# Two modulated transformer layers: three attention mixers and a gated feed-forward

A Trainium2 kernel in Tile, and a series of changes to it. Each change is traced through the code, then its result is given.

For each of two layers the kernel runs a gated linear attention scan, sliding-window attention and neighbourhood attention over 1024 image and 256 context tokens, then an output projection and a gated feed-forward whose gate and up products use a seven-product block scheme. Fp32 operands are split into a high and a low F32R part and multiplied as three TensorE products that accumulate in PSUM; VectorE, ScalarE and GpSimd form norms, activations and sums, and DRAM tiles carry results between phases. Python generators such as `chain`, `proj` and `rest` are interleaved by `merge`, so the order in which they are advanced is the order of the code. Tiles come from tagged pools with a fixed number of slots, given out in the order of first writes, and tracked reads and writes of each tile order the engines and the DMAs. The modulation vectors live in `modT[l]`, 48 columns per layer, computed beside other work before the lines that use them.

## The inputs

The reference program's inputs, by name, type and shape:

~~~text
x: float32 [1, 1024, 1024]
c: float32 [1, 1024]
ctx: float32 [1, 256, 1024]
c_ctx: float32 [1024]
w_mod: float32 [2, 1024, 6144]
b_mod: float32 [2, 6144]
norm_mix: float32 [2, 1024]
norm_ffn: float32 [2, 1024]
w_in: float32 [2, 1024, 2848]
gla_wa2_f: float32 [2, 16, 256]
gla_ba_f: float32 [2, 256]
gla_wa2_b: float32 [2, 16, 256]
gla_ba_b: float32 [2, 256]
gla_norm: float32 [2, 256]
na_rpb: float32 [2, 6, 15, 31]
swa_sink: float32 [2, 6]
w_out: float32 [2, 1024, 1024]
w_gate: float32 [2, 1024, 2816]
w_up: float32 [2, 1024, 2816]
w_down: float32 [2, 2816, 1024]
final_norm: float32 [1024]
~~~

## The kernel

This version passes the check below. Parts that the changes do not touch are left out, as marked.

~~~python
import math
from contextlib import ExitStack
import numpy as np
import concourse.bass as bass
import concourse.tile as tile
from concourse import mybir
from concourse.masks import make_identity
from concourse._compat import with_exitstack
F32 = mybir.dt.float32
F32R = mybir.dt.float32r
I32 = mybir.dt.int32
AF = mybir.ActivationFunctionType
ALU = mybir.AluOpType
AX = mybir.AxisListType
PSUM = bass.MemoryType.PSUM
DRAM = bass.MemoryType.DRAM
D = 1024
KD = 8
T = 1024
C = 256
N = T + C
DEPTH = 2
FF = 2816
NF = FF // 128
EPS = 1e-6
BIG = 1e30
B0, B1, BC = (0, 512), (512, 512), (1024, 256)
KR = (4, 16)
RP_H, RP_W = 23, 63
# ... lines 30 to 76 left out
def hybrid_layers(ctx: ExitStack, tc: tile.TileContext, A, K, out):
    nc = tc.nc
    V, S, G, PE, SY = nc.vector, nc.scalar, nc.gpsimd, nc.tensor, nc.sync
    cst = ctx.enter_context(tc.tile_pool(name="cst", bufs=1))
    big = ctx.enter_context(tc.tile_pool(name="big", bufs=1))
    wp = ctx.enter_context(tc.tile_pool(name="wp", bufs=1))
    wk = ctx.enter_context(tc.tile_pool(name="wk", bufs=1))
    sm = ctx.enter_context(tc.tile_pool(name="sm", bufs=8))
    ps = ctx.enter_context(tc.tile_pool(name="ps", bufs=1, space=PSUM))
    dr = ctx.enter_context(tc.tile_pool(name="dr", bufs=1, space=DRAM))
    uid = [0]
    def nm(s):
        uid[0] += 1
        return f"{s}_{uid[0]}"
    def t_h(s, dt=F32R):
        return big.tile([128, N], dt, tag="h", name=nm(s), bufs=16)
    def t_s(s, dt=F32):
        return big.tile([128, N], dt, tag="s5", name=nm(s), bufs=9)
    def t_w2(s, shape=(128, 512), dt=F32):
        return wk.tile(list(shape), dt, tag="w2", name=nm(s), bufs=6)
    def t_ev(s):
        return wk.tile([128, 512], F32, tag="ev", name=nm(s), bufs=3)
    def t_rt(s):
        return wk.tile([128, 112], F32, tag="rt", name=nm(s), bufs=2)
    def t_p(s):
        return wk.tile([128, 640], F32, tag="p5", name=nm(s), bufs=4)
    def p_a(s):
        return ps.tile([128, 512], F32, tag="pa", name=nm(s), bufs=2)
    def p_b(s):
        return ps.tile([128, 512], F32, tag="pb", name=nm(s), bufs=3)
    def p_c(s):
        return ps.tile([128, 512], F32, tag="pc", name=nm(s), bufs=3)
    turn = [0]
    def either(f, g, s):
        turn[0] ^= 1
        return (f if turn[0] else g)(s)
    def small(s, w=1):
        return sm.tile([128, w], F32, tag=f"s{w}", name=nm(s), bufs=7)
    ident = cst.tile([128, 128], F32, name="ident")
    make_identity(nc, ident)
    ones = cst.tile([128, 1], F32, name="ones")
    G.memset(ones, 1.0)
    mhalf = cst.tile([128, 1], F32, name="mhalf")
# ... lines 120 to 132 left out
    pv = cst.tile([128, 64], F32, name="pv")
    bmT = cst.tile([128, 96], F32, name="bmT")
# ... lines 135 to 137 left out
    sT = cst.tile([128, KD, 32], F32, name="sT")
# ... lines 139 to 142 left out
    swam = cst.tile([128, 384], F32, name="swam")
    bones = cst.tile([128, 2], F32, name="bones")
    tri = cst.tile([128, 2, 128], F32, name="tri")
    zsel = cst.tile([112, 2], F32, name="zsel")
# ... lines 147 to 151 left out
    modT = [cst.tile([128, 2, 48], F32, name=f"modT{l}") for l in range(DEPTH)]
    av = [cst.tile([128, 2, 2, 8], F32, name=f"av{l}") for l in range(DEPTH)]
    fq = cst.tile([128, 40], F32, name="fq")
    wz = [None] * DEPTH
    nsink = [cst.tile([128, 6], F32, name=f"nsink{l}") for l in range(DEPTH)]
    qsc = cst.tile([128, 1], F32, name="qsc")
    G.memset(qsc[0:64], -0.125)
    G.memset(qsc[64:128], 1.0)
    xD = [dr.tile([128, KD, N], F32, name=f"xD{l}") for l in range(DEPTH)]
    xmD = [dr.tile([128, N], F32, name=f"xmD{k}") for k in range(KD)]
    aD = [dr.tile([128, N], F32, name=f"aD{f}") for f in range(NF)]
    yD = [[dr.tile([D, n], F32, name=f"yD{l}_{o}") for (o, n) in (B0, B1, BC)] for l in range(DEPTH)]
    vswD = [dr.tile([N, 128], F32, name=f"vswD{l}") for l in range(DEPTH)]
    vcD = [dr.tile([C, 384], F32, name=f"vcD{l}") for l in range(DEPTH)]
    vD = [dr.tile([T, 384], F32, name=f"vD{l}") for l in range(DEPTH)]
    naD = [[dr.tile([2, 128, N], F32, name=f"naD{l}_{i}") for i in range(6)] for l in range(DEPTH)]
    swD = [[dr.tile([2, 128, N], F32, name=f"swD{l}_{i}") for i in range(4)] for l in range(DEPTH)]
    sgD = [[dr.tile([128, N], F32, name=f"sgD{l}_{i}") for i in range(2)] for l in range(DEPTH)]
    laD = [[dr.tile([128, N], F32, name=f"laD{l}_{i}") for i in range(4)] for l in range(DEPTH)]
    rpD = [dr.tile([6, RP_H, RP_W], F32, name=f"rpD{l}") for l in range(DEPTH)]
    def t_raw(name, shape, dt=F32):
        return wp.tile(shape, dt, tag="wr", name=nm(name), bufs=2)
    def run(gen):
        for _ in gen:
            pass
    def merge(a, b, na, nb, drain=True):
        live = [True, True]
        while live[0] or (drain and live[1]):
            for i, (g, n) in enumerate(((a, na), (b, nb))):
                for _ in range(n):
                    if live[i]:
                        try:
                            r = next(g)
                        except StopIteration:
                            live[i] = False
                            break
                        yield r
    def seq(*gens):
        for g in gens:
            yield from g
    def split(raw, name, shape, engine=V):
        h = wp.tile(shape, F32R, tag="wx", name=nm(name + "h"), bufs=8)
        S.activation(h, raw, AF.Copy)
        l = wp.tile(shape, F32R, tag="wx", name=nm(name + "l"), bufs=8)
# ... lines 196 to 216 left out
    def rev(t, off, dims):
        return bass.AP(tensor=t.tensor, offset=t.offset + off, ap=[list(t.ap[0])] + dims)
# ... lines 219 to 246 left out
    def modulation(l, u0, u1, alloc, bank):
        def fetch(i):
            u, q = u0 + i // 4, i % 4
            if u == u1:
                return None
            rv = alloc().rearrange("p (k f) -> p k f", k=2)
            G.dma_start(rv, A["w_mod"][l, 256 * q:256 * q + 256, 512 * u:512 * u + 512]
                        .rearrange("(k p) f -> p k f", p=128))
            return rv
        ahead = fetch(0)
        yield
        for u in range(u0, u1):
            mac = wk.tile([128, 128], F32, tag="mac", name=nm("mac"), bufs=1)
            for q in range(4):
                rv, ahead = ahead, fetch(4 * (u - u0) + q + 1)
                acc = bank("mod")
                for k in range(2):
                    for j in range(4):
                        PE.matmul(acc[32 * j:32 * j + 32, 0:128], sT[:, 2 * q + k, :], rv[:, k, 128 * j:128 * j + 128],
                                  start=(k == 0), stop=(k == 1), tile_position=(0, 32 * j))
                if q == 0:
                    V.tensor_copy(mac, acc[:, 0:128])
                else:
                    V.tensor_tensor(mac, mac, acc[:, 0:128], ALU.add)
                yield
            tp = bank("modt")
            PE.transpose(tp[:, 0:128], mac, ident)
            for v in range(2):
                V.tensor_tensor(modT[l][:, v, 4 * u:4 * u + 4],
                                tp[:, 0:128].rearrange("p (j r) -> p j r", r=32)[:, :, v],
                                bmT[:, 48 * l + 4 * u:48 * l + 4 * u + 4], ALU.add)
            if u == 3 or u == 9:
                mod_vectors(l, u // 6)
            yield
# ... lines 281 to 312 left out
    def modulate(l, which, x, rs, k, hh, hl, blk, pool):
        o, n = blk
        v = 1 if o == 1024 else 0
        a = av[l][:, which, v, k:k + 1]
        b = modT[l][:, v, 24 * which + k:24 * which + k + 1]
        hi, lo = hh[k][:, o:o + n], hl[k][:, o:o + n]
        t = t_ev("nt")[:, :n]
        if pool:
            G.tensor_tensor(t, x, rs, ALU.mult)
            S.activation(hi, t, AF.Identity, bias=b, scale=a)
            V.tensor_scalar(t, t, a, b, ALU.mult, ALU.add)
            V.tensor_tensor(lo, t, hi.bitcast(F32), ALU.subtract)
        else:
            V.scalar_tensor_tensor(t, x, a, rs, ALU.mult, ALU.mult)
            S.activation(hi, t, AF.Identity, bias=b)
            V.scalar_tensor_tensor(lo, t, b, hi.bitcast(F32), ALU.add, ALU.subtract)
# ... lines 329 to 350 left out
    def prep(l):
        raw = t_raw("wzr", [112, 4, 128])
        G.memset(raw, 0.0)
        for d, (w2, b2) in enumerate((("gla_wa2_f", "gla_ba_f"), ("gla_wa2_b", "gla_ba_b"))):
            b = 56 * d
            rv = raw.rearrange("r (p d) c -> r d p c", d=2)
            for r in range(3):
                SY.dma_start(rv[b + 16 * r:b + 16 * r + 16, d], A[w2][l].rearrange("r (p c) -> r p c", c=128))
            for r in range(2):
                SY.dma_start(rv[b + 48 + r:b + 49 + r, d],
                             A[b2][l].rearrange("(o p c) -> o p c", o=1, c=128))
        rf = raw.rearrange("r a b -> r (a b)")
        wz[l] = cst.tile([112, 4, 128], F32R, tag="wz", name=nm("wz"))
        hi = t_w2("wzh", (112, 512), F32R)
        V.tensor_copy(hi, rf)
        lo = t_w2("wzl", (112, 512))
        V.tensor_tensor(lo, rf, hi.bitcast(F32), ALU.subtract)
        V.tensor_scalar(lo, lo, zsel[:, 1:2], None, ALU.mult)
        V.scalar_tensor_tensor(wz[l].rearrange("r a b -> r (a b)"), hi.bitcast(F32), zsel[:, 0:1], lo,
                               ALU.mult, ALU.add)
        SY.dma_start(nsink[l], A["swa_sink"][l:l + 1, :].broadcast_to([128, 6]))
        V.tensor_scalar(nsink[l], nsink[l], -1.0, None, ALU.mult)
        z = t_w2("rz", (6, RP_H * 21))
        G.memset(z, 0.0)
        zv = rpD[l].rearrange("h a b -> h (a b)").rearrange("h (t f) -> h t f", t=3)
        for i in range(3):
            SY.dma_start(zv[:, i], z)
        rb = t_w2("rb", (6, 465))
        SY.dma_start(rb, A["na_rpb"][l].rearrange("h a b -> h (a b)"))
        rv = t_w2("rv", (6, 465))
        V.tensor_scalar(rv, rev(rb, 464, [[-1, 465]]), -1.0, None, ALU.mult)
        SY.dma_start(rpD[l][:, 4:19, 16:47], rv.rearrange("h (a b) -> h a b", b=31))
    def gla(l, hh, hl, ctx_out, before, given):
        w_in = A["w_in"][l]
        vt = [t_s("gv"), t_s("gv")]
# ... lines 386 to 454 left out
        def chain():
            state = [[None, None], [None, None]]
            for d, blk, visit in ((0, BC, 0), (1, BC, 1), (0, B0, 0), (1, B1, 0), (0, B1, 1), (1, B0, 1)):
                for p in range(2):
                    state[p][d] = yield from gla_block(l, p, d, blk, visit, qT[p], kT[p], oT[p], vtile,
                                                       state[p][d], ctx_out or blk is not BC)
# ... lines 461 to 491 left out
    def gla_block(l, p, d, blk, visit, qT, kT, oT, vtile, st_in, full):
# ... lines 493 to 534 left out
        sx = wk.tile([128, 7, 64], F32, tag="sx", name=nm("sx"), bufs=2)
        st_out = wk.tile([128, 64], F32, tag="gst", name=nm("gst"), bufs=6)
# ... lines 537 to 556 left out
        first = [True, True]
        def onto(h, c0, n, lhsT, rhs, row):
            PE.matmul(op[64 * h:64 * h + 64, c0:c0 + n], lhsT, rhs, start=first[h], stop=True,
                      tile_position=(row, 64 * h), skip_group_check=True)
            first[h] = False
# ... lines 562 to 602 left out
    def swa_proj(l, hh, hl, ctx_out):
        w_in = A["w_in"][l]
        for g in range(2):
            ws = wtok(w_in, ((2208 + 192 * g, 192), (2592 + 64 * g, 64), (2720 + 64 * g, 64)), (2, 3) if g == 0 else ())
            for o, n in (BC, B0, B1):
                sts = []
                for j in range(n // 128):
                    t = o // 128 + j
                    pt = p_a("swp")
                    c0 = 0
                    if o == 1024 and not ctx_out:
                        c0 = 192
                    proj_tok(ws, hh, hl, t, pt[:, c0:320], c0, 320 - c0)
                    st = t_p("swst")
                    with tc.high_priority(600):
                        tm = t_ev("swtm")
                        S.activation(tm[:, 256:320], pt[:, 256:320], AF.Copy)
                        SY.dma_start(vswD[l][t * 128:(t + 1) * 128, 64 * g:64 * g + 64], tm[:, 256:320])
                        if o < 1024:
                            m4 = tm[:, 0:256].rearrange("p (h a c) -> p h a c", a=2, c=32)
                            rt = t_rt("rt")[:, 0:96]
                            SY.dma_start(rt, K["rope"][:, t, :])
                            V.tensor_tensor(st[:, 0:256].rearrange("p (h c) -> p h c", c=32),
                                            pt[:, 0:256].rearrange("p (h c) -> p h c", c=32),
                                            rt[:, 0:32].unsqueeze(1).to_broadcast([128, 8, 32]), ALU.mult)
                            V.tensor_tensor(m4, rev(pt, 32, [[64, 4], [-32, 2], [1, 32]]),
                                            rt[:, 32:96].rearrange("p (a c) -> p a c", a=2).unsqueeze(1)
                                            .to_broadcast([128, 4, 2, 32]), ALU.mult)
                            G.tensor_tensor(st[:, 0:256], st[:, 0:256], tm[:, 0:256], ALU.add)
                        else:
                            if c0:
                                G.memset(st[:, 128:192], 0.0)
                            V.tensor_copy(st[:, c0:256], pt[:, c0:256])
                    sts.append(st)
                    yield
                for i in range(1 if o == 1024 and not ctx_out else 0, 2):
                    tt = p_a("tab")
                    for j, st in enumerate(sts):
                        PE.transpose(tt[:, j * 128:(j + 1) * 128], st[:, 128 * i:128 * i + 128], ident)
                    with tc.high_priority(600):
                        store_parts(swD[l][2 * g + i], tt, o, n, qsc if i else -0.125)
    def nv_proj(l, hh, hl):
        w_in = A["w_in"][l]
        ws = wtok(w_in, ((1824, 384),), (3,))
        for t in range(10):
            pt = p_a("nvp")
            proj_tok(ws, hh, hl, t, pt, 0, 384)
            ev = t_ev("nvev")
            S.activation(ev[:, :384], pt[:, :384], AF.Copy)
            dst = vD[l][t * 128:(t + 1) * 128, :] if t < 8 else vcD[l][(t - 8) * 128:(t - 7) * 128, :]
            SY.dma_start(dst, ev[:, :384])
            yield
    def nqk_proj(l, hh, hl, ctx_out):
        w_in = A["w_in"][l]
        for p in range(3):
            for qk in range(2):
                w = wcols(w_in, 1056 + 384 * qk + 128 * p)
                for blk in (BC, B0, B1):
                    o, n = blk
                    if blk is BC and qk == 0 and not ctx_out:
                        continue
                    pt = p_a("nqk")
                    proj_T(w, hh, hl, blk, pt)
                    store_parts(naD[l][2 * p + qk], pt, o, n, 1.0 if qk else -0.125, qk == 0 and blk is not BC)
                    yield
# ... lines 668 to 681 left out
    def softmax_pair(nl, emit_loc, emit_ctx, bias, nsk, m, sums):
        sc = p_c("sc")
        pr = [t_p("P") if nsk is not None else wp.tile([128, 640], F32, tag="wx", name=nm("P"), bufs=8)
# ... lines 685 to 697 left out
        for i in range(2):
            P = pr[i][:, 0:nl + 256]
# ... lines 700 to 723 left out
    def pv_pair(pT, nck, vfun, op):
        for c in range(nck):
            for i in range(2):
                o = ((c % 2) * 2 + i) * 128
                line[:] = [PE.matmul(op[64 * i:64 * i + 64], vfun(i, c), pT[c // 2][:, o:o + 128],
                                     start=(c == 0), stop=(c == nck - 1), tile_position=(0, 64 * i))]
    def denominators(mins, sums, nt, nsk=None, grid=False):
        bc = t_w2("bc")
        n = 128 * nt
# ... lines 733 to 760 left out
    def pipeline(tiles):
        late = []
        def step(scores=None):
            if scores is None or len(late) == 2:
                turns, values = late.pop(0)
# ... lines 766 to 777 left out
    def swa_mix(l, ctx_out):
# ... lines 779 to 817 left out
        def tiles():
            for pair in (((0, 0), (0, 1)), ((1, 0), (1, 1)), ((0, 2), (1, 2))):
# ... lines 820 to 822 left out
                for b, grp in enumerate(((0, 1, 2, 3), (4, 5, 6, 7), (8, 9))[:3 if ctx_out else 2]):
                    box = {}
                    for jt, i in enumerate(grp):
                        yield tile(pair, qs, nsk, b, i, jt, len(grp), box)
        return pipeline(tiles())
    CS = (0, 8, 24, 32)
    PAT = (0, 1, 1, 2)
    PCOL = (16, 8, 0)
    def na_mix(l, ctx_out):
# ... lines 832 to 834 left out
        def tile(p, qs, ks, half, n, nt, gms, vw, box):
# ... lines 836 to 841 left out
            def scores():
                if n == 0:
                    box["m"], box["sums"] = small("m", 8), small("sums", 8)
                box[n] = softmax_pair(
                    0 if ctx_tile else 384,
                    lambda j, dst: qk(dst, qs[j], ks[j], qsl, ksl),
                    lambda j, dst: qk(dst, qs[j], ks[j], qsl, lambda x: x[:, T:N]),
                    lambda j: gms[j][:, PAT[n] * 384:(PAT[n] + 1) * 384],
                    None, box["m"][:, 2 * n:2 * n + 2], box["sums"][:, 2 * n:2 * n + 2])
            def vf(a, c):
                if c < 3 and not ctx_tile:
# ... lines 853 to 856 left out
            def turns():
                box[n] = turn_pair(box[n], 2 if ctx_tile else 5, (p_a, p_a, p_b))
                if n == nt - 1:
                    box["ys"] = denominators(box["m"], box["sums"], nt, grid=not ctx_tile)
            def values():
                if n == 0:
# ... lines 863 to 869 left out
        def tiles():
            for p in range(3):
# ... lines 872 to 879 left out
                if ctx_out:
                    box = {}
                    for n in range(2):
                        yield tile(p, qs, ks, 2, n, 2, None, vw, box)
                gts = []
                for i in range(2):
                    gt = t_raw("gt", [128, 16, 48])
                    h = 2 * p + i
                    t = rpD[l]
                    for r in range(8):
                        src = bass.AP(tensor=t.tensor, offset=t.offset + h * RP_H * RP_W + r * RP_W,
                                      ap=[[1, 16], [RP_W, 16], [1, 48]])
                        SY.dma_start(gt[16 * r:16 * r + 16], src)
                    gts.append(gt)
                for half in range(2):
                    gms = []
                    for i in range(2):
# ... lines 897 to 899 left out
                        for pi in range(3):
                            v = gm[:, pi * 384:(pi + 1) * 384].rearrange("p (a b) -> p a b", b=32)
                            G.tensor_tensor(v, v, rev(gts[i], (15 - a0) * 48 + 47 - PCOL[pi], [[-48, 12], [-1, 32]]),
                                            ALU.add)
                        gms.append(gm)
                    box = {}
                    for n in range(4):
                        yield tile(p, qs, ks, half, n, 4, gms, vw, box)
        return pipeline(tiles())
    def out_proj(l, blks):
# ... lines 910 to 912 left out
        for k in range(KD):
            SY.dma_start(x[k][:, :nn], xD[l][:, k, :nn])
        ss, add = square_sums(x, blks)
        with tc.issue_after(exps[0].ins):
            S.preload_act_table(AF.Silu)
        def part(grp):
# ... lines 919 to 924 left out
            for m in range(KD):
                w = wcols(A["w_out"][l], 128 * m)
                for o, n in grp:
                    pt = either(p_a, p_c, "op")
                    proj_T(w, yh, yl, (o, n), pt)
                    v = 1 if o == 1024 else 0
# ... lines 931 to 934 left out
                yield
        run(part(blks[:-1]))
        def norms():
            for blk in blks[:-1]:
# ... lines 939 to 941 left out
                for k in range(KD):
                    xv = x[k][:, blk[0]:blk[0] + blk[1]]
                    if blk == BC:
                        modulate(l, 1, xv, r[:, :C], k, yh, yl, blk, False)
                    else:
                        scaled(l, xv, r, k, yh, yl, blk)
                    yield
        run(merge(part(blks[-1:]), norms(), 1, 2))
        return x, yh, yl, block_rstd(ss, blks[-1])
    def scaled(l, xv, rs, k, hh, hl, blk):
# ... lines 952 to 958 left out
    def t_x(s, dt=F32R):
        return wp.tile([128, 2, 512], dt, tag="wx", name=nm(s), bufs=8)
# ... lines 961 to 963 left out
    def token_sums(l, x, yh, yl, rs, ops, ctx_too):
# ... lines 965 to 969 left out
        db = sm.tile([128, 4], F32, tag="db", name=nm("db"), bufs=1)
# ... lines 971 to 976 left out
        def low(v, b, dst):
            V.scalar_tensor_tensor(dst[1], v, b, dst[0].bitcast(F32), ALU.add, ALU.subtract)
        last = None
        for k in range(4):
            scale(k)
            v11, v12 = half(x[k], 0), half(x[k], 1)
            V.tensor_tensor(v11, v12, v11, ALU.subtract)
        for k in range(4):
            ops["t1"][k] = [half(yh[k], 1), half(yl[k], 1)]
            S.activation(ops["t1"][k][0], half(x[k], 0), AF.Copy)
            last = V.tensor_tensor(ops["t1"][k][1], half(x[k], 0), ops["t1"][k][0].bitcast(F32), ALU.subtract)
        yield
        b2 = [modT[l][:, 0, 28 + k:29 + k] for k in range(4)]
        for k in range(4):
            with tc.issue_after(last.ins):
                scale(k + 4)
            v12, v22 = half(x[k], 1), half(x[k + 4], 1)
# ... lines 994 to 1021 left out
    def gates_seven(l, x, yh, yl, rs, ctx_too):
        order = ("b11", "b21", "t1", "t3", "t2", "b22", "t4")
        jobs = [(f, w) for f in range(0, NF, 2) for w in ("w_gate", "w_up")]
        early = 3 if ctx_too else 4
        ops = {w: [None] * 4 for w in order}
        for k in range(4):
            ops["b11"][k] = [yh[k][:, 0:512], yl[k][:, 0:512]]
            ops["b21"][k] = [yh[k + 4][:, 0:512], yl[k + 4][:, 0:512]]
        def load(f, name, i):
            t = t_raw("wr", [128, KD, 128])
            c0 = 128 * (f + i)
            SY.dma_start(t, A[name][l][:, c0:c0 + 128].rearrange("(k p) f -> p k f", p=128))
# ... lines 1034 to 1040 left out
        def weights():
            for f, name in jobs[:early]:
                a11, a12 = load(f, name, 0)
                yield made(a11)
                yield made(a12)
            for j, (f, name) in enumerate(jobs):
                a11, a12 = load(f, name, 0)
                a21, a22 = load(f, name, 1)
# ... lines 1049 to 1063 left out
        feed = weights()
        ready = [next(feed) for _ in range(3)]
        def take():
            w = ready.pop(0)
            new = next(feed, None)
            if new is not None:
                ready.append(new)
            return [[t.rearrange("p (k f) -> p k f", f=128)[:, k] for t in w] for k in range(4)]
        def product(i, bank, start):
            w, b = take(), ops[order[i]]
            for k in range(4):
                for q, (p, m) in enumerate(((0, 0), (0, 1), (1, 0))):
                    pieces = b[k][m] if isinstance(b[k][m], list) else [b[k][m]]
                    n = 512 // len(pieces)
                    for c, v in enumerate(pieces):
                        PE.matmul(bank[:, n * c:n * c + n], w[k][p], v, start=(start and k == 0 and q == 0),
                                  stop=(k == 3 and q == 2), skip_group_check=not start)
            return w
        def context(w, half, bank):
            for k in range(4):
                for q, (p, y) in enumerate(((0, yh), (0, yl), (1, yh))):
                    PE.matmul(bank[:, 0:C], w[k][p], y[4 * half + k][:, T:N], start=(half == 0 and k == 0 and q == 0),
                              stop=(half == 1 and k == 3 and q == 2))
        def context_done(j, i, bank):
            f = jobs[j][0] + i
            if j % 2 == 0:
                c = wk.tile([128, 7, 64], F32, tag="sx", name=nm("gc"), bufs=2)
                gates[j, "c", i] = c = c.rearrange("p a b -> p (a b)")[:, 0:C]
                S.activation(c, bank[:, 0:C], AF.Silu)
                return
            c = t_ev("uc")[:, 0:C]
            V.tensor_tensor(c, gates.pop((j - 1, "c", i)), bank[:, 0:C], ALU.mult)
            SY.dma_start(aD[f][:, T:N], c)
        gates = {}
        def result(j, i):
            c = t_ev("us") if j % 2 else t_p("gs")[:, 0:512]
            gates[j, i] = c
            return c
        def done(j, i):
            c, f = gates[j, i], jobs[j][0]
            if j % 2 == 0:
                S.activation(c, c, AF.Silu)
                return
            G.tensor_tensor(c, c, gates.pop((j - 1, i)), ALU.mult)
            SY.dma_start(aD[f + i // 2][:, 512 * (i % 2):512 * (i % 2) + 512], c)
            gates.pop((j, i))
# ... lines 1110 to 1114 left out
        def first_products(j, pa, pb):
# ... lines 1116 to 1123 left out
            return pa, pb
        sums = token_sums(l, x, yh, yl, rs, ops, ctx_too)
        held = {}
        for j in range(2):
            held[j] = first_products(j, p_a("q1"), p_b("q2"))
            first_sum(j, *held[j])
            if j == 0:
                next(sums)
        held[2] = first_products(2, p_c("q1"), p_b("q2"))
        next(sums)
        if early == 4:
            held[3] = first_products(3, p_b("q1"), p_b("q2"))
        run(sums)
        for j in range(len(jobs)):
            if j < early:
                pa, pb = held.pop(j)
            else:
                pa, pb = first_products(j, p_a("q1"), p_b("q2"))
            if j not in (0, 1):
                first_sum(j, pa, pb)
# ... lines 1144 to 1153 left out
            G.tensor_tensor(p5, p5, u2, ALU.add)
            G.tensor_tensor(c22, c22, p5, ALU.add)
            done(j, 3)
            product(5, pc, False)
            V.tensor_tensor(result(j, 1), u2, pc, ALU.add)
            done(j, 1)
            if ctx_too:
                bank = p_b("qc")
                context(take(), 0, bank)
            w = product(6, pd, False)
            if ctx_too:
                context(w, 1, bank)
                context_done(j, 1, bank)
            V.tensor_tensor(result(j, 2), u2, pd, ALU.add)
            done(j, 2)
    def modulation_behind(l, u0, u1, row, sums, wide, ahead, every):
        nu, nv = u1 - u0, 2 if u0 == 0 else 1
        part = wk.tile([128, 128], F32, tag="mac", name=nm("mpart"), bufs=1)
        pv4 = part[:, 0:16 * nu * nv].rearrange("p (v b) -> p v b", v=nv)
        todo = [(u, k) for u in range(u0, u1) for k in range(KD)]
        def rows():
            for u, k in todo:
                r = row("wm")[:, 0:512]
                G.dma_start(r, A["w_mod"][l, 128 * k:128 * k + 128, 512 * u:512 * u + 512])
                yield r
        feed, ready, acc = rows(), [], None
        for u, k in todo:
            while len(ready) < ahead:
                r = next(feed, None)
                if r is None:
                    break
                ready.append(r)
            r = ready.pop(0)
            if k == 0:
                acc = sums()
            for v in range(nv):
                if k == 0:
                    V.tensor_scalar(acc[v], r, sT[:, k, v:v + 1], None, ALU.mult)
                else:
                    V.scalar_tensor_tensor(acc[v], r, sT[:, k, v:v + 1], acc[v], ALU.mult, ALU.add)
            if k == KD - 1:
                for v in range(nv):
                    t = wide("mtr")[:, 0:512]
                    V.transpose(t, acc[v])
                    V.tensor_reduce(pv4[:, v, 16 * (u - u0):16 * (u - u0) + 16],
                                    t.rearrange("p (b c) -> p b c", c=32), axis=AX.X, op=ALU.add)
            if k % every == every - 1:
                yield
        sel = wide("sel")[:, 0:512]
        V.memset(sel, 0.0)
        for g in range(4):
            r = slice(32 * g, 32 * g + 32)
            V.tensor_copy(rev(sel[r], 0, [[160, 4], [1, 32]]), ident[r, r].unsqueeze(1).to_broadcast([32, 4, 32]))
        tp = p_c("modt")
        n = 4 * nu * nv
        for q in range(4):
            PE.matmul(tp[:, 0:n], sel[:, 128 * q:128 * q + 128],
                      part[:, 0:4 * n].rearrange("p (m q) -> p q m", q=4)[:, q], start=(q == 0), stop=(q == 3))
        V.tensor_tensor(modT[l][:, 0:nv, 4 * u0:4 * u1], tp[:, 0:n].rearrange("p (v j) -> p v j", v=nv),
                        bmT[:, 48 * l + 4 * u0:48 * l + 4 * u1].unsqueeze(1).to_broadcast([128, nv, 4 * nu]), ALU.add)
        w = 0 if u0 == 0 else 1
        for v in range(nv):
            V.scalar_tensor_tensor(av[l][:, w, v], modT[l][:, v, 24 * w + 8:24 * w + 16], 1.0,
                                   pv[:, 16 + 16 * w + 8 * l:24 + 16 * w + 8 * l], ALU.add, ALU.mult)
        yield
    def down_next(l):
        def sums(m, hs, n, pt):
            for f0 in range(0, NF, KD):
                nf = min(KD, NF - f0)
                r = t_raw("wr", [128, KD, 128])
                SY.dma_start(r[:, 0:nf], A["w_down"][l][128 * f0:128 * (f0 + nf), 128 * m:128 * m + 128]
                             .rearrange("(k p) f -> p k f", p=128))
                w = split(r[:, 0:nf], "wd", [128, nf, 128])
                for f in range(f0, f0 + nf):
                    for q, (i, b) in enumerate(((0, 0), (0, 1), (1, 0))):
                        PE.matmul(pt[:, 0:n], w[i][:, f - f0, :], hs[f][b], start=(f == 0 and q == 0),
                                  stop=(f == NF - 1 and q == 2))
        def take(f, o, n, dst):
            r = t_w2("ar")[:, 0:n]
            G.dma_start(r, aD[f][:, o:o + n])
            halve(dst, r)
            return dst
        def block(blk, hs, xs, aside, steps):
            o, n = blk
            v = 1 if blk == BC else 0
            ss = t_w2("ss")[:, 0:n]
            for m in range(KD):
                SY.dma_start(xs[m], xmD[m][:, o:o + n])
            for m in range(KD):
                pt = either(p_a, p_b, "pd")
                sums(m, hs, n, pt)
                V.scalar_tensor_tensor(xs[m], pt[:, 0:n], modT[l][:, v, 40 + m:41 + m], xs[m], ALU.mult, ALU.add)
                if blk != BC:
                    S.dma_start(xD[l + 1][:, m, o:o + n], xs[m])
                if m == 0:
                    S.activation(ss, xs[m], AF.Square)
                else:
                    sq = t_ev("sq")[:, 0:n]
                    S.activation(sq, xs[m], AF.Square)
                    V.tensor_tensor(ss, ss, sq, ALU.add)
                if m in steps:
                    for _ in range(steps[m]):
                        next(aside, None)
            return token_rstd(ss, n)
        def sums_of():
            t = t_x("macc", F32)
            return [t[:, 0], t[:, 1]]
        aside = modulation_behind(l + 1, 0, 4, t_w2, sums_of, t_ev, 3, 2)
        rqs = []
        for o in (0, 512):
            hs = []
            for f in range(NF):
                t = (t_h if f < 16 else t_s)("ha", F32R)
                hs.append(take(f, o, 512, [t[:, 0:512], t[:, 512:1024]]))
            xs = []
            for i in range(3):
                t = t_s("xm")
                xs += [t[:, 0:512], t[:, 512:1024]]
            xs += [t_p("xm")[:, 0:512] for _ in range(2)]
            rqs.append(block((o, 512), hs, xs, aside, {m: 2 for m in range(1, 6)}))
        run(aside)
        hs, t = [], None
        for f in range(NF):
            if f % 2 == 0:
                t = t_x("hc").rearrange("p a b -> p (a b)") if f < 8 else t_s("hc", F32R)
            o = 512 * (f % 2)
            hs.append(take(f, T, C, [t[:, o:o + C], t[:, o + C:o + 2 * C]]))
        hh, hl = [t_h("hh") for _ in range(KD)], [t_h("hl") for _ in range(KD)]
        def norms():
            for rq, (o, n) in zip(rqs, (B0, B1)):
                rs = across(rq, n)
                for k in range(KD):
                    xv = t_w2("xn")
                    G.dma_start(xv, xD[l + 1][:, k, o:o + n])
                    modulate(l + 1, 0, xv, rs, k, hh, hl, (o, n), False)
                    if k % 2:
                        yield
        xs = []
        for i in range(4):
            t = t_p("xm")
            xs += [t[:, 0:C], t[:, C:2 * C]]
        rq = block(BC, hs, xs, norms(), {m: 1 for m in range(KD)})
        def last():
            rs = across(rq, C)
            for k in range(KD):
                modulate(l + 1, 0, xs[k], rs[:, 0:C], k, hh, hl, BC, False)
        return hh, hl, last
    def down_blocks(l, gain):
        def hidden(o):
            for f in range(NF):
                t = (t_h if f < 16 else t_s)("ha", F32R)
                r = t_w2("ar")
                G.dma_start(r, aD[f][:, o:o + 512])
                hs.append([t[:, 0:512], t[:, 512:1024]])
                halve(hs[f], r)
        def sums(m, pts):
            for f0 in range(0, NF, KD):
                nf = min(KD, NF - f0)
                r = t_raw("wr", [128, KD, 128])
                SY.dma_start(r[:, 0:nf], A["w_down"][l][128 * f0:128 * (f0 + nf), 128 * m:128 * m + 128]
                             .rearrange("(k p) f -> p k f", p=128))
                w = split(r[:, 0:nf], "wd", [128, nf, 128])
                if len(pts) == 1:
                    product(pts[0], w, f0, nf)
                else:
                    kept.append((w, f0, nf))
        def product(span, w, f0, nf):
            pt, c0, n = span
            for f in range(f0, f0 + nf):
                for q, (i, b) in enumerate(((0, 0), (0, 1), (1, 0))):
                    PE.matmul(pt[:, 0:n], w[i][:, f - f0, :], hs[f][b][:, c0:c0 + n],
                              start=(f == 0 and q == 0), stop=(f == NF - 1 and q == 2))
        def rows(o):
            res = []
            for m in range(KD):
                if m >= 4:
                    xm = t_p("xm")[:, 0:512]
                elif m % 2 == 0:
                    t = t_s("xm")
# ... lines 1333 to 1335 left out
                SY.dma_start(xm, xmD[m][:, o:o + 512])
                res.append(xm)
            return res
        def add(x, m, span):
            pt, c0, n = span
            V.scalar_tensor_tensor(x[m][:, c0:c0 + n], pt[:, 0:n], modT[l][:, 0, 40 + m:41 + m],
                                   x[m][:, c0:c0 + n], ALU.mult, ALU.add)
        hs, kept = [], []
        hidden(0)
        x0 = rows(0)
        for m in range(KD):
            span = (either(p_a, p_b, "pd"), 0, 512)
            sums(m, [span])
            add(x0, m, span)
        hs.clear()
        hidden(512)
        spans = []
        for m in range(2):
            spans.append((p_a("pd"), 0, 512))
            sums(m, spans[m:])
            for j in range(2):
                final_block(x0, gain, (256 * m + 128 * j, 128))
# ... lines 1358 to 1361 left out
        for m in range(2, KD - 1):
            span = (p_a("pd"), 0, 512)
            sums(m, [span])
            add(x1, m, span)
            if m == 4:
                tops = [final_top(x1, 128 * j, (p_c if j < 3 else p_b)("ft")) for j in range(4)]
        spans = [(p_a("pd"), 256 * i, 256) for i in range(2)]
        sums(KD - 1, spans)
        for i in range(2):
            for w in kept:
# ... lines 1372 to 1375 left out
    def final_half(x, t0, i, tp, sq):
        for k in range(4):
            PE.transpose(tp[:, k * 128:(k + 1) * 128], x[4 * i + k][:, t0:t0 + 128], ident)
        S.activation(t_ev("fj"), tp, AF.Square, accum_out=sq[:, i:i + 1])
    def final_top(x, t0, tp):
        sq = small("fs", 8)
        final_half(x, t0, 0, tp, sq)
        return tp, sq
    def final_rest(x, gain, t0, base, top, tp):
# ... lines 1385 to 1389 left out
        fo = wp.tile([128, D], F32, tag="wx", name=nm("fo"), bufs=8)
# ... lines 1391 to 1397 left out
    def first_load(blk):
# ... lines 1399 to 1402 left out
        for j in range(nt):
# ... lines 1404 to 1407 left out
            S.activation(t_w2("junk", (128, D), mybir.dt.bfloat16), r, AF.Square, accum_out=sq[:, j:j + 1])
            raws.append(r)
        inverse_root(sq[:, :nt], sq[:, :nt], 1.0 / D, nt)
        return raws, across(sq, n)
    def first_turn(blk, raws, k, dst):
# ... lines 1413 to 1416 left out
        S.activation(dst, tp[:, :n], AF.Copy)
        SY.dma_start(xD[0][:, k, blk[0]:blk[0] + n], dst)
        return tp[:, :n]
    ctx_raws, ctx_rs = first_load(BC)
    ctx_x = [t_s("xc") for _ in range(2)]
    def ctx_part(k):
        return ctx_x[k // 4][:, (k % 4) * C:(k % 4 + 1) * C]
    for k in range(KD):
        first_turn(BC, ctx_raws, k, ctx_part(k))
    modulation_first(0)
    for l in range(DEPTH):
        ctx_out = l < DEPTH - 1
        blks = (BC, B0, B1) if ctx_out else (B0, B1)
        if l == 0:
            hh, hl = [t_h("hh") for _ in range(KD)], [t_h("hl") for _ in range(KD)]
            def first_context():
                for k in range(KD):
                    modulate(0, 0, ctx_part(k), ctx_rs[:, :C], k, hh, hl, BC, k % 2 == 1)
            held = {}
            def first_fetch(blk):
                held[blk] = first_load(blk)
            def first_norm(blk):
                raws, rs = held[blk]
                for k in range(KD):
                    xt = first_turn(blk, raws, k, t_p("xe")[:, :blk[1]])
                    modulate(0, 0, xt, rs[:, :blk[1]], k, hh, hl, blk, False)
            given = [wcols(A["w_in"][0], c0, e) for c0, e in ((256, G), (0, G))]
            first_context()
            first_fetch(B0)
            before = {(B0[0], 0): [lambda: first_norm(B0)], (B0[0], 1): [lambda: first_fetch(B1)],
                      (B1[0], 0): [lambda: first_norm(B1)], (B1[0], 1): [load_constants, lambda: prep(0)]}
        else:
            given = ()
            before = {(BC[0], 0): [last_norm], (BC[0], 1): [lambda: prep(1)]}
        chain, finish = gla(l, hh, hl, ctx_out, before, given)
        if l == 0:
            rest = modulation(l, 4, 12, lambda: t_raw("wm", [128, 1024]), p_a)
        else:
            rest = modulation_behind(l, 4, 12, t_w2, lambda: [t_ev("macc")], t_ev, 1, 2)
        proj = seq(swa_proj(l, hh, hl, ctx_out), nv_proj(l, hh, hl), nqk_proj(l, hh, hl, ctx_out))
        proj = merge(proj, rest, 2, 1)
        run(merge(chain(), proj, 1, 1, False))
        run(merge(seq(finish(), swa_mix(l, ctx_out)), proj, 1, 1))
        run(na_mix(l, ctx_out))
        x, hh, hl, rs = out_proj(l, blks)
        gates_seven(l, x, hh, hl, rs, ctx_out)
        if ctx_out:
            hh, hl, last_norm = down_next(l)
        else:
            gain = t_s("gain")[:, 0:D]
            SY.dma_start(gain, A["final_norm"].rearrange("(o d) -> o d", o=1).broadcast_to([128, D]))
            down_blocks(l, gain)
_INS = ['x', 'c', 'ctx', 'c_ctx', 'w_mod', 'b_mod', 'norm_mix', 'norm_ffn', 'w_in', 'gla_wa2_f', 'gla_ba_f',
        'gla_wa2_b', 'gla_ba_b', 'gla_norm', 'na_rpb', 'swa_sink', 'w_out', 'w_gate', 'w_up', 'w_down', 'final_norm']
_OUTS = [((1, 1024, 1024), 'float32')]
def kernel(**inputs):
    import numpy as _np
    import concourse.bacc as _bacc
    import concourse.tile as _tile
    from concourse import mybir as _mybir
    from concourse.bass_utils import run_bass_kernel_spmd as _run
    nc = _bacc.Bacc("TRN2", target_bir_lowering=False, num_devices=1)
    arrays, ins, consts = {}, {}, {}
    for name in _INS:
        a = _np.ascontiguousarray(inputs[name])
        arrays[f"in_{name}_dram"] = a
        ins[name] = nc.dram_tensor(f"in_{name}_dram", a.shape, _mybir.dt.from_np(a.dtype), kind="ExternalInput").ap()
    for name, a in host_constants().items():
        arrays[f"in_const_{name}_dram"] = a
        consts[name] = nc.dram_tensor(f"in_const_{name}_dram", a.shape, _mybir.dt.from_np(a.dtype),
                                      kind="ExternalInput").ap()
    outs = []
    for i, (shape, dtype) in enumerate(_OUTS):
        dt = _mybir.dt.from_np(_np.dtype(dtype))
        outs.append(nc.dram_tensor(f"out_{i}_dram", shape, dt, kind="ExternalOutput").ap())
# ... lines 1492 to 1497 left out
~~~

## The check

Each version is built for the chip and then run in the instruction-level simulator with its race detector on. The run must end, and the outputs must be finite and agree with the reference within bounds. A version can fail by a data race (a PSUM bank conflict among them), a semaphore race, a deadlock, NaN or inf, wrong values, a read of memory that it has not written, or a refusal by the build. The simulator fills memory that was never written with NaN and refuses most reads of bytes that still belong to an earlier tile. Tile gives a tile its slot at its first write; tiles of one tag take their slots in the order in which the code first writes them, while other ready work may be reordered; a deadlock over slots is found when the kernel is built.

## Change 1, to the kernel above

~~~diff
--- before.py
+++ after.py
@@ -1166,7 +1166,7 @@
                 context_done(j, 1, bank)
             V.tensor_tensor(result(j, 2), u2, pd, ALU.add)
             done(j, 2)
-    def modulation_behind(l, u0, u1, row, sums, wide, ahead, every):
+    def modulation_behind(l, u0, u1, row, sums, wide, ahead):
         nu, nv = u1 - u0, 2 if u0 == 0 else 1
         part = wk.tile([128, 128], F32, tag="mac", name=nm("mpart"), bufs=1)
         pv4 = part[:, 0:16 * nu * nv].rearrange("p (v b) -> p v b", v=nv)
@@ -1197,7 +1197,7 @@
                     V.transpose(t, acc[v])
                     V.tensor_reduce(pv4[:, v, 16 * (u - u0):16 * (u - u0) + 16],
                                     t.rearrange("p (b c) -> p b c", c=32), axis=AX.X, op=ALU.add)
-            if k % every == every - 1:
+            if k % 2:
                 yield
         sel = wide("sel")[:, 0:512]
         V.memset(sel, 0.0)
@@ -1258,7 +1258,7 @@
         def sums_of():
             t = t_x("macc", F32)
             return [t[:, 0], t[:, 1]]
-        aside = modulation_behind(l + 1, 0, 4, t_w2, sums_of, t_ev, 3, 2)
+        aside = modulation_behind(l + 1, 0, 4, t_w2, sums_of, t_ev, 3)
         rqs = []
         for o in (0, 512):
             hs = []
@@ -1452,7 +1452,7 @@
         if l == 0:
             rest = modulation(l, 4, 12, lambda: t_raw("wm", [128, 1024]), p_a)
         else:
-            rest = modulation_behind(l, 4, 12, t_w2, lambda: [t_ev("macc")], t_ev, 1, 2)
+            rest = modulation_behind(l, 4, 12, t_p, lambda: [t_p("macc")[:, 0:512]], t_ev, 2)
         proj = seq(swa_proj(l, hh, hl, ctx_out), nv_proj(l, hh, hl), nqk_proj(l, hh, hl, ctx_out))
         proj = merge(proj, rest, 2, 1)
         run(merge(chain(), proj, 1, 1, False))
~~~

The change drops the parameter `every` for a fixed `if k % 2:` and moves layer 1's `modulation_behind` rows and `macc` to `t_p`, fetching two rows ahead. Two things are to be checked: whether the four `p5` slots suffice for `macc`, the fetched rows and the `swst` tiles `swa_proj` holds in `sts`, and whether both callers still yield at the steps an `every` of 2 gave.

`merge(proj, rest, 2, 1)` runs two steps of `swa_proj`, then one of `rest`. Layer 1's first writes in `p5` are therefore: `BC`'s two `swst`; rows 0 and 1, `macc`, row 2; `B0`'s `swst` 0 and 1; rows 3 and 4; `swst` 2 and 3; rows 5 and 6.

Row 4 can be consumed early, because its `V.scalar_tensor_tensor` writes only the `macc` already held. Then `macc` and `swst` 0 to 2 fill all four slots and `swst` 3 waits. `macc` is last read at k = 7, which needs rows 5 to 7, queued behind `swst` 3. `swst` 0 to 2 must each be transposed for i = 0 and i = 1. The first `tab` holds one of two `pa` slots until `store_parts` has read it, after its fourth transpose reads `swst` 3. The fourth `swp` holds the other until `swst` 3 is written from it. The second `tab` gets no slot, so no `swst` is freed: a deadlock.

For the yields, `if k % 2:` is true at k = 1, 3, 5 and 7, exactly as with `every` of 2, and both calls drop the argument.

Verdict: it deadlocks.

Result: the version deadlocked.

~~~text
DeadlockException: Deadlock detected!
Tile wt_3187_18534 (needed by I-18535, InstDMACopy from kernel.py::212) is waiting for a slot of tag 'wr' of pool 'wp' (bufs=2); all of that tag's slots are held by wt_3181_18518, wt_3184_18526.
Tile wth_3182_18522 (needed by I-18523, InstActivation from kernel.py::194) is waiting for a slot of tag 'wx' of pool 'wp' (bufs=8); all of that tag's slots are held by wth_3009_17607, wth_3012_17615, wth_3015_17623, wth_3018_17631, wtl_3010_17609, wtl_3013_17617, wtl_3016_17625, wtl_3019_17633.
Tile swst_3106_18083 (needed by I-18089, InstTensorTensor from kernel.py::625) is waiting for a slot of tag 'p5' of pool 'wk' (bufs=4); all of that tag's slots are held by macc_3051_17770, swst_3068_17843, swst_3085_17919, swst_3100_18029.
[cut]
~~~

## Change 2, to the kernel above

~~~diff
--- before.py
+++ after.py
@@ -1452,7 +1452,7 @@
         if l == 0:
             rest = modulation(l, 4, 12, lambda: t_raw("wm", [128, 1024]), p_a)
         else:
-            rest = modulation_behind(l, 4, 12, t_w2, lambda: [t_ev("macc")], t_ev, 1, 2)
+            rest = modulation_behind(l, 4, 12, t_p, lambda: [t_p("macc")[:, 0:512]], t_ev, 2, 4)
         proj = seq(swa_proj(l, hh, hl, ctx_out), nv_proj(l, hh, hl), nqk_proj(l, hh, hl, ctx_out))
         proj = merge(proj, rest, 2, 1)
         run(merge(chain(), proj, 1, 1, False))
~~~

The change takes layer 1's `modulation_behind` rows and `macc` from `t_p` instead of `t_w2` and `t_ev`, fetches two rows ahead and yields every fourth row. Two things are to be checked: whether `rest` still completes `modT[1]` before `out_proj` reads it, and whether the `swst` tiles in `sts` can all get `p5` slots while `macc` or a row in `ready` holds one.

`rest` has 8 units of 8 rows; yielding every fourth row gives 16 yields and one after the tail. The inner `merge` drains by default, and `run(merge(seq(finish(), swa_mix(l, ctx_out)), proj, 1, 1))` drains `proj` before `na_mix` and `out_proj` are called. The tail that writes `modT[1]` thus precedes its readers in the code.

One step of `rest` follows every two of `swa_proj`. The first writes in `p5` run: `BC`'s two `swst`; rows 0 and 1, `macc`, rows 2 to 4; `B0`'s `swst` 0 and 1; rows 5 to 8; `swst` 2 and 3; row 9 and a new `macc`. At k = 7 the first `macc` is transposed and freed, and `swst` 2 takes a slot. Row 8, fetched ahead, stays in `ready`.

Now row 8 and `swst` 0 to 2 fill the four slots and `swst` 3 waits. Row 8's reader at k = 0 writes the new `macc`, which is behind `swst` 3. Freeing any `swst` needs both `tab` tiles, but the two `pa` slots hold the first `tab`, which needs `swst` 3, and the fourth `swp`, read to write `swst` 3. Nothing can move.

Verdict: it deadlocks.

Result: the version deadlocked.

~~~text
DeadlockException: Deadlock detected!
Tile wt_3199_18568 (needed by I-18569, InstDMACopy from kernel.py::212) is waiting for a slot of tag 'wr' of pool 'wp' (bufs=2); all of that tag's slots are held by wt_3193_18552, wt_3196_18560.
Tile wth_3194_18556 (needed by I-18557, InstActivation from kernel.py::194) is waiting for a slot of tag 'wx' of pool 'wp' (bufs=8); all of that tag's slots are held by wth_3009_17607, wth_3012_17615, wth_3015_17623, wth_3018_17631, wtl_3010_17609, wtl_3013_17617, wtl_3016_17625, wtl_3019_17633.
Tile swst_3111_18098 (needed by I-18104, InstTensorTensor from kernel.py::625) is waiting for a slot of tag 'p5' of pool 'wk' (bufs=4); all of that tag's slots are held by swst_3070_17849, swst_3087_17925, swst_3105_18044, wm_3099_17978.
[cut]
~~~

## Change 3, to the kernel above

~~~diff
--- before.py
+++ after.py
@@ -1239,12 +1239,11 @@
             ss = t_w2("ss")[:, 0:n]
             for m in range(KD):
                 SY.dma_start(xs[m], xmD[m][:, o:o + n])
-            for m in range(KD):
                 pt = either(p_a, p_b, "pd")
                 sums(m, hs, n, pt)
                 V.scalar_tensor_tensor(xs[m], pt[:, 0:n], modT[l][:, v, 40 + m:41 + m], xs[m], ALU.mult, ALU.add)
                 if blk != BC:
-                    S.dma_start(xD[l + 1][:, m, o:o + n], xs[m])
+                    SY.dma_start(xD[l + 1][:, m, o:o + n], xs[m])
                 if m == 0:
                     S.activation(ss, xs[m], AF.Square)
                 else:
~~~

The change loads each `xs[m]` inside the compute loop of `block` and issues the `xD[l + 1]` stores from `SY` instead of `S`. Two things are to be checked: whether the `SY` queue, with stores waiting on `xs[m]` among the `wr` loads, always advances, and whether the `xs` tiles, first written later, keep an order in `s5` and `p5` that lets every tile get its slot.

For each m the `SY` queue now carries one load of `xs[m]`, three `wr` loads (f0 = 0, 8, 16) and, for `B0` and `B1`, one store. The store waits for `V.scalar_tensor_tensor`, which needs `xs[m]` and the matmuls of m, and so only `SY` loads already ahead of it. The two `wr` slots are freed by `split`, whose printed copy runs on `S`. No `SY` entry waits for a later one, so the queue advances. By the Trainium skill's DMA page, SP and ACT queues feed the same 16 engines and data has landed at the full semaphore count; `norms` reads `xD[l + 1]` through that tracked dependency.

In `s5` the order stays six `ha`, three `xm` (now at m = 0, 2, 4), then the next block's six `ha` and three `xm`, then `BC`'s seven `hc`, on nine slots. As `aside`, `modulation_behind` allocates from `t_w2`, `t_x`, `t_ev`, `p_c` and the `mac` tag, and the printed lines of `norms` and `modulate` from `t_w2` and `t_ev`, none in `s5` or `p5`. In `p5` come `xs[6]` and `xs[7]` per block, then four tiles for `BC` on four slots. Each slot is freed by matmuls, squares or stores earlier in the code, so every tile gets one.

Verdict: it passes the check.

Result: the version passed the check.

## Change 4, to the kernel above

This one passes the check and is taken as given; later changes start from it.

~~~diff
--- before.py
+++ after.py
@@ -1258,7 +1258,9 @@
         def sums_of():
             t = t_x("macc", F32)
             return [t[:, 0], t[:, 1]]
-        aside = modulation_behind(l + 1, 0, 4, t_w2, sums_of, t_ev, 3, 2)
+        rest = modulation_behind(l + 1, 4, 12, t_w2, lambda: [t_ev("macc")], t_ev, 2, 2)
+        first = modulation_behind(l + 1, 0, 4, t_w2, sums_of, t_ev, 3, 2)
+        aside = (None for g in (first, rest) for _ in g)
         rqs = []
         for o in (0, 512):
             hs = []
@@ -1270,8 +1272,7 @@
                 t = t_s("xm")
                 xs += [t[:, 0:512], t[:, 512:1024]]
             xs += [t_p("xm")[:, 0:512] for _ in range(2)]
-            rqs.append(block((o, 512), hs, xs, aside, {m: 2 for m in range(1, 6)}))
-        run(aside)
+            rqs.append(block((o, 512), hs, xs, aside, {m: 3 for m in range(1, 7)}))
         hs, t = [], None
         for f in range(NF):
             if f % 2 == 0:
@@ -1297,7 +1298,7 @@
             rs = across(rq, C)
             for k in range(KD):
                 modulate(l + 1, 0, xs[k], rs[:, 0:C], k, hh, hl, BC, False)
-        return hh, hl, last
+        return hh, hl, last, rest
     def down_blocks(l, gain):
         def hidden(o):
             for f in range(NF):
@@ -1447,12 +1448,15 @@
                       (B1[0], 0): [lambda: first_norm(B1)], (B1[0], 1): [load_constants, lambda: prep(0)]}
         else:
             given = ()
-            before = {(BC[0], 0): [last_norm], (BC[0], 1): [lambda: prep(1)]}
+            def more(n):
+                for _ in range(n):
+                    next(rest, None)
+            before = {(b[0], i): [lambda: more(2)] for b in (B0, B1, BC) for i in range(4)}
+            before[BC[0], 0] = [last_norm]
+            before[BC[0], 1] = [lambda: prep(1)]
+            before[BC[0], 3] = [lambda: run(rest)]
         chain, finish = gla(l, hh, hl, ctx_out, before, given)
-        if l == 0:
-            rest = modulation(l, 4, 12, lambda: t_raw("wm", [128, 1024]), p_a)
-        else:
-            rest = modulation_behind(l, 4, 12, t_w2, lambda: [t_ev("macc")], t_ev, 1, 2)
+        rest = modulation(l, 4, 12, lambda: t_raw("wm", [128, 1024]), p_a) if l == 0 else iter(())
         proj = seq(swa_proj(l, hh, hl, ctx_out), nv_proj(l, hh, hl), nqk_proj(l, hh, hl, ctx_out))
         proj = merge(proj, rest, 2, 1)
         run(merge(chain(), proj, 1, 1, False))
@@ -1461,7 +1465,7 @@
         x, hh, hl, rs = out_proj(l, blks)
         gates_seven(l, x, hh, hl, rs, ctx_out)
         if ctx_out:
-            hh, hl, last_norm = down_next(l)
+            hh, hl, last_norm, rest = down_next(l)
         else:
             gain = t_s("gain")[:, 0:D]
             SY.dma_start(gain, A["final_norm"].rearrange("(o d) -> o d", o=1).broadcast_to([128, D]))
~~~

## Change 5, on top of change 4

~~~diff
--- before.py
+++ after.py
@@ -1259,8 +1259,7 @@
             t = t_x("macc", F32)
             return [t[:, 0], t[:, 1]]
         rest = modulation_behind(l + 1, 4, 12, t_w2, lambda: [t_ev("macc")], t_ev, 2, 2)
-        first = modulation_behind(l + 1, 0, 4, t_w2, sums_of, t_ev, 3, 2)
-        aside = (None for g in (first, rest) for _ in g)
+        aside = seq(modulation_behind(l + 1, 0, 4, t_w2, sums_of, t_ev, 3, 2), rest)
         rqs = []
         for o in (0, 512):
             hs = []
~~~

The change builds `aside` with `seq`, whose `yield from` replaces the generator expression that looped over `first` and `rest`. Two things are to be checked: whether `block` still advances the first modulation to its end before any step of `rest`, and whether the partly consumed `rest` can still be resumed by `more` and `run(rest)` after `down_next` returns and `aside` is dropped.

The first modulation has 4 × 8 = 32 rows and yields every second one, plus once after its tail: 17 yields. `block` takes 3 steps at each m from 1 to 6, so 18 per block and 36 over both. `seq` hands calls 1 to 17 to the first generator, whose tail has then written columns 0 to 15 of `modT[1]`; `rest` gets the other 19. That order holds.

`rest` needs 64 / 2 + 1 = 33 yields, so it stands suspended after 38 rows, inside the `yield from g` of `seq`. `aside` is a local of `down_next`, passed to `block` only as an argument. When `down_next` returns, its last reference goes and Python closes the suspended generator. A `yield from` passes that close to its inner generator, so `rest` is closed too; the `for _ in g` of the version it starts from did not pass it on.

`next(rest, None)` in `more` now returns at once and `run(rest)` loops zero times. The tail that writes `modT[l][:, 0:nv, 4 * u0:4 * u1]`, columns 16 to 47, is never emitted, yet `add` in `down_blocks` reads columns 40 to 47: memory never written.

Verdict: it reads memory that it has not written, or goes out of bounds.

Result: the version read memory that it had not written, or went out of bounds.

~~~text
RuntimeError: Attempt to read data for sbuf tensor modT1_114 (id: 19) accessed memory that's uninitialized
~~~
